# A change to a kernel

A Trainium2 kernel in raw Bass. Each change is traced through the code before it is run; then its result is given, and at the end why.

## The inputs

From the reference program:

~~~python
D_MODEL = 1024
BATCH = 1
SEQ = 512
DEPTH = 2
DEC_BATCH = 8
DEC_SEQ = 1
PAST_LEN = 1024
PAGE_SIZE = 128
HEAD_DIM = 64
H_RET = 8
H_SB = 8
RET_WIDTH = H_RET * HEAD_DIM
SB_WIDTH = H_SB * HEAD_DIM
IN0_WIDTH = 4 * RET_WIDTH + 4 * SB_WIDTH
RET_CHUNK = 128
ROPE_BASE = 10000.0
Q_BLOCK = 128
H_NSA = 16
G_NSA = 2
HPG = H_NSA // G_NSA
NSA_WIDTH = H_NSA * HEAD_DIM
KV_WIDTH = G_NSA * HEAD_DIM
IN1_SIZES = (NSA_WIDTH, KV_WIDTH, KV_WIDTH, KV_WIDTH, KV_WIDTH, KV_WIDTH, KV_WIDTH, NSA_WIDTH, 3 * H_NSA)
IN1_WIDTH = NSA_WIDTH * 2 + KV_WIDTH * 6 + 3 * H_NSA
CMP_BLOCK = 32
SEL_BLOCK = 64
TOP_N = 16
WINDOW = 512
FORCE_BONUS = 1000.0
NEG_INF = -1e30
EPS = 1e-6
kernel_name = 'hybrid_retention_stickbreak_nsa_step'
~~~

The reference program's inputs, by name, type and shape:

~~~text
x_prompt: float32 [1, 512, 1024]
x_sample: float32 [8, 1, 1024]
state_ret: float32 [8, 8, 64, 64]
cache_sb_k: float32 [80, 128, 8, 64]
cache_sb_v: float32 [80, 128, 8, 64]
cache_cmp_k: float32 [80, 128, 2, 64]
cache_cmp_v: float32 [80, 128, 2, 64]
cache_sel_k: float32 [80, 128, 2, 64]
cache_sel_v: float32 [80, 128, 2, 64]
cache_win_k: float32 [8, 512, 2, 64]
cache_win_v: float32 [8, 512, 2, 64]
page_table: int32 [8, 8]
norm0_g: float32 [1024]
w_in0: float32 [1024, 4096]
ret_gn_g: float32 [8, 64]
sb_qn_g: float32 [64]
sb_kn_g: float32 [64]
w_out0: float32 [1024, 1024]
norm1_g: float32 [1024]
w_in1: float32 [1024, 2864]
nsa_qn_g: float32 [64]
cmp_kn_g: float32 [64]
sel_kn_g: float32 [64]
win_kn_g: float32 [64]
cmp_pe: float32 [32, 64]
w_cmp_k: float32 [32, 64, 64]
w_cmp_v: float32 [32, 64, 64]
w_out1: float32 [1024, 1024]
~~~

## The kernel

This version passes the check below. Parts that the changes do not touch are left out, as marked.

~~~python
import math
from contextlib import ExitStack, contextmanager
import numpy as np
import concourse.bass as bass
from concourse import mybir
F32 = mybir.dt.float32
I32 = mybir.dt.int32
ALU = mybir.AluOpType
ACT = mybir.ActivationFunctionType
AX = mybir.AxisListType
P = 128
D = 1024
KT = D // P
SEQ = 512
NT = SEQ // P
NB = 8
# ... lines 17 to 23 left out
CH = 512
# ... lines 25 to 37 left out
SECTION = [(i + 4) % 8 for i in range(8)]
# ... lines 39 to 51 left out
NAUX = _n
def constants():
# ... lines 54 to 60 left out
    row, col = i[:, None], i[None, :]
# ... lines 62 to 82 left out
    put("half_ones", (row // DH == np.arange(2)[None, :]))
    put("mean_ones", (row // DH == col // DH) / DH)
# ... lines 85 to 99 left out
class Steps:
    def __init__(self, eng, sem):
        self.eng, self.sem, self.n, self.base = eng, sem, 0, 0
    def done(self, ins):
        ins.then_inc(self.sem, 1)
        self.n += 1
        self.eng.wait_ge(self.sem, self.base + self.n)
    @contextmanager
    def loop(self, count, steps, first=0):
        start = self.n
        with self.eng.Fori(0, count) as i:
            self.base, self.n = i * steps + start, 0
            yield i + first
# ... lines 113 to 116 left out
        self.sem, self.names, self.given = sem, names, 0
# ... lines 118 to 123 left out
def build(nc, ins, outs):
    with ExitStack() as ctx:
        def sb(name, shape, dt=F32):
            return ctx.enter_context(nc.sbuf_tensor(name, shape, dt))
        def sem(name):
            return ctx.enter_context(nc.semaphore(name))
        def dram(name, shape):
            return nc.dram_tensor(name, shape, F32, kind="Internal").ap()
        ps = ctx.enter_context(nc.psum_tensor("ps", [P, 8, CH], F32))
        z = sb("z", [P, NT + 1, W0])
        wring = sb("wring", [P, 2, KT, CH])
        xres = sb("xres", [P, NT + 1, D])
        aux = sb("consts", [P, NAUX])
        NX, NQ, NPAGES = KT * (SEQ + NB), NB * HW, 4 * HW
        arena = sb("arena", [P, NX + NQ + NPAGES])
        xnT = arena[:, 0:NX].rearrange("p (k n) -> p k n", k=KT)
        qbc = arena[:, NX:NX + NQ].rearrange("p (b c) -> p b c", b=NB)
        pages = arena[:, NX + NQ:].rearrange("p (s c) -> p s c", s=4)
        work = sb("work", [P, 3072])
        S_ret = sb("S_ret", [P, NHP, DH])
        kqT = sb("kqT", [P, 2 * NHP * NB])
        stats = sb("stats", [P, 96])
        table = sb("table", [1, NB * NPG], I32)
        def cst(name, rows=P):
            lo, hi = AT[name]
            return aux[0:rows, lo:hi]
        def flat(a):
            return a.rearrange("p a b -> p (a b)")
        xflat = flat(xres[:])
# ... lines 153 to 159 stand in the diff
        act_step, dve_step, pool_step = sem("act_step"), sem("dve_step"), sem("pool_step")
        xn_ready, xt_summed, xnT_ready = sem("xn_ready"), sem("xt_summed"), sem("xnT_ready")
        mm_done, bank_free = sem("mm_done"), sem("bank_free")
        ssq_ready, rstd_ready = sem("ssq_ready"), sem("rstd_ready")
        sq_sent, sq_spread = sem("sq_sent"), sem("sq_spread")
        sections_ready = sem("sections_ready")
        ret_staged, ret_turned, ret_T, ret_att, ret_attm, ret_kd, ret_o, ret_kv, ret_S, ret_done = (
            sem("ret_" + x) for x in ("staged", "turned", "T", "att", "attm", "kd", "o", "kv", "S", "done"))
        gn_sum, gn_rstd = sem("gn_sum"), sem("gn_rstd")
        sb_staged, sb_turned, sb_T, sb_z, sb_ln, sb_sp, sb_la, sb_masked, sb_a, sb_o, sb_mixed = (
            sem("sb_" + x) for x in ("staged", "turned", "T", "z", "ln", "sp", "la", "masked", "a", "o", "mixed"))
        ds_scores, ds_ln, ds_sp, ds_la, ds_lasum, ds_a, ds_stage, ds_o, ds_om, ds_row, ds_mixed = (
            sem("ds_" + x) for x in ("scores", "ln", "sp", "la", "lasum", "a", "stage", "o", "om", "row", "mixed"))
        rs_in, rs_turned, rs_kqT, rs_S, rs_t, rs_sum, rs_row, rs_sent, rs_back, rs_done = (
            sem("rs_" + x) for x in ("in", "turned", "kqT", "S", "t", "sum", "row", "sent", "back", "done"))
        rv_sent = sem("rv_sent")
        zeroed, zeroed_stats, rstd_x = sem("zeroed"), sem("zeroed_stats"), sem("rstd_x")
        mix_turned, mix_T, xr_loaded = sem("mix_turned"), sem("mix_T"), sem("xr_loaded")
        stored = sem("stored")
        rows = [P] * NT + [NB]
        NCHUNK0 = W0 // CH
        NC1 = -(-W1 // CH)
# ... lines 182 to 185 left out
        ckT, rk1, cvT = work[:, 0:N_CMP], work[:, 272:544], work[:, 816:1088]
        cv_s = work[:, 1088:1344]
        cv_pair = work[:, 1344:1600]
        cvT_pair = work[:, 544:672]
        q_bh, kn_bh, QT = work[:, 1664:1728], work[:, 1728:1984], work[:, 1984:2112]
        o_cmp, q_dup = work[:, 2112:2240], work[:, 2240:2368]
        kn_bg = work[0:NB * G, 2368:2624]
        small = work[:, 2624:2880]
        pick = work[0:NB * G, 2880:2960]
        prod = work[:, 2976:3040]
        q_one, p_one = work[:, 3040:3040 + HN], work[:, 272:272 + 12 * HN]
# ... lines 197 to 201 left out
        KTs = [arena[:, 6208:6720], arena[:, 6720:7232], work[:, 272:784]]
# ... lines 203 to 214 left out
        wcmp = [wring[:, u].rearrange("p k c -> p (k c)").rearrange("p (l m) -> p l m", l=CB) for u in range(2)]
        d_q, d_kv, d_g, d_o = (dram("d_q", (NB, D)), dram("d_kv", (NB, G, 4, DH)), dram("d_g", (NB, 3 * HN)), dram("d_o", (NB, D)))
# ... lines 217 to 221 left out
        cm_turned, cm_T, cmp_turned, cmp_T, cm_proj, cm_sq, cm_mean, cm_rstd, ckT_ready, cvT_ready = (
            sem("cm_" + x) for x in ("turned", "T", "p_turned", "p_T", "proj", "sq", "mean", "rstd", "ckT", "cvT"))
# ... lines 224 to 233 left out
        sk_turned, sk_T, sk_scored = (sem("sk_" + x) for x in ("turned", "T", "scored"))
        sv_loaded = [sem(f"sv_loaded{q}") for q in range(3)]
        sv_used, sv_staged, sv_T, sv_sent, sv_row = (sem("sv_" + x) for x in ("used", "staged", "T", "sent", "row"))
        def sec(t, s, r=None):
            return z[0:(r or rows[t]), t, s * HW:(s + 1) * HW]
        def quarters(a, e):
            return [(c // P * 32, c, min(c + P, e)) for c in range(a, e, P)]
        def heads(a):
            return a.rearrange("p (h d) -> p h d", d=DH)
        def bc(a, shape):
            return a.broadcast_to(shape)
        def page_group(eng, name, col, dst, sem_):
            src = ins[name].rearrange("n p g d -> n p (g d)")
# ... lines 247 to 256 left out
        tmp = work[:, 0:512]
        tmp2 = work[:, 512:1024]
        zs = work[:, 1024:1536]
        spz = work[:, 1536:2048]
        tail = work[:, 2048:2560]
        lnz = work[:, 2560:3072]
        a_st = work[:, 1536:2048].rearrange("p (j c) -> p j c", c=32)
        om = arena[:, 0:NB * HW]
        A_rs, B_rs = arena[:, NX:NX + 2048], arena[:, NX + 2048:NX + NQ]
        def by_pair(a):
            return a.rearrange("p (b a e) -> p b a e", b=NB, a=NHP)
        with nc.Block() as block:
            @block.sync
# ... lines 270 to 287 stand in the diff
                        sp.dma_start(wring[:, u], w_in0[:, :, bass.ds(i * 2 * CH + u * CH, CH)]).then_inc(w_loaded[u], 16)
                sp.wait_ge(bank_free, 5 + 5 * 7)
                sp.dma_start(d_rv, sec(NT, RV)).then_inc(rv_sent, 16)
                sp.wait_ge(rv_sent, 16)
                sp.wait_ge(ds_scores, 1)
                for u in range(2):
                    half = slice(u * DH, (u + 1) * DH)
                    sp.dma_start(by_pair(A_rs)[half], ins["state_ret"].rearrange("b (a u) d e -> u d b a e", u=2)[u]).then_inc(rs_in, 16)
                    for b in range(NB):
                        row = d_rv.rearrange("b (a u e) -> b u a e", u=2, e=DH)[b, u]
                        sp.dma_start(by_pair(B_rs)[half, b], row.partition_broadcast(DH)).then_inc(rs_in, 16)
                w_out0 = ins["w_out0"].rearrange("(k p) n -> p k n", p=P)
                for u in range(2):
                    sp.wait_ge(mm_done, 5 * (7 + u))
                    sp.dma_start(wring[:, u], w_out0[:, :, u * CH:(u + 1) * CH]).then_inc(w_loaded[u], 16)
# ... lines 303 to 323 left out
                sp.dma_start(xres[:, 0:NT, :], x_tiles).then_inc(xr_loaded, 16)
                sp.dma_start(xres[0:NB, NT, :], x_rows).then_inc(xr_loaded, 16)
                for k, name in ((18, "cache_win_k"), (19, "cache_win_v")):
                    store(outs[f"o{k}"].rearrange("b s g d -> b (s g d)")[:, 0:511 * G * DH],
                          ins[name].rearrange("b s g d -> b (s g d)")[:, G * DH:512 * G * DH])
                w_in1 = ins["w_in1"].rearrange("(k p) n -> p k n", p=P)
                for c in range(NC1):
                    n, w = 10 + c, min(CH, W1 - c * CH)
                    sp.wait_ge(mm_done, 5 * (n - 1))
                    sp.dma_start(wring[:, n % 2, :, 0:w], w_in1[:, :, c * CH:c * CH + w]).then_inc(w_loaded[n % 2], 16)
                    if c == 1:
                        sp.wait_ge(mix_turned, 5)
                        sp.wait_ge(s_table, 16)
# ... lines 337 to 343 left out
                sp.dma_start(d_q, z[0:NB, NT, Q1:Q1 + D]).then_inc(r_sent, 16)
# ... lines 345 to 349 left out
                sp.dma_start(stats[:, 0:3], d_g.rearrange("b (h x) -> (b h) x", x=3)).then_inc(r_back, 16)
                sp.dma_start(kn_bg, d_kv.rearrange("b g k e -> (b g) (k e)")).then_inc(r_back, 16)
                with sp.Fori(0, 2) as r:
# ... lines 353 to 363 left out
                for u in range(2):
                    sp.wait_ge(cm_proj, u + 1)
                    sp.dma_start(wring[:, u], w_out1[:, :, u * CH:(u + 1) * CH]).then_inc(w_loaded[u], 16)
# ... lines 367 to 375 left out
                for u in range(2):
                    cols = slice(u * CH, (u + 1) * CH)
                    for t in range(0, NT, 2):
                        sp.wait_ge(bank_free, 5 + 80 + 5 * u + t + 2)
                        store(outs["o0"].rearrange("b (t p) d -> p (b t) d", p=P)[:, t:t + 2, cols], xres[:, t:t + 2, cols])
                    sp.wait_ge(bank_free, 5 + 85 + 5 * u)
# ... lines 382 to 384 left out
            def _(pool):
                pool.dma_start(table[:], ins["page_table"].rearrange("(o b) n -> o (b n)", o=1)).then_inc(s_table, 16)
                pool.wait_ge(s_table, 16)
                pool.wait_ge(s_aux, 16)
                pool.sem_inc(page_free, 4)
                def load_pages(cache, before):
                    src = ins[cache].rearrange("n p h d -> n p (h d)")
                    with pool.Fori(0, NB * NPG // 4) as r:
                        for u in range(4):
                            pool.wait_ge(page_free, r * 4 + (before + u + 1))
# ... lines 395 to 398 left out
                with pool.Fori(0, NT) as t:
                    pool.wait_ge(ret_staged, t + 1)
                    nc.gpsimd.tensor_tensor(heads(kd), heads(qk_st[:, HW:2 * HW]),
                                            bc(cst("k_decay").unsqueeze(2), [P, H, DH]), ALU.mult).then_inc(ret_kd, 1)
                    pool.wait_ge(ret_kv, t + 1)
                load_pages("cache_sb_v", NB * NPG)
                for v, wname in enumerate(("w_cmp_k", "w_cmp_v")):
                    pool.wait_ge(mm_done, 5 * (10 + NC1 - 1 + v))
                    nc.gpsimd.memset(wring[:, v], 0.0).then_inc(wz, 1)
                    pool.wait_ge(wz, v + 1)
                    for g in range(G):
                        pool.dma_start(wcmp[v][g * DH:(g + 1) * DH, :, g * DH:(g + 1) * DH],
                                       ins[wname].rearrange("l d e -> d l e")).then_inc(wcmp_loaded[v], 16)
# ... lines 412 to 415 left out
                pool.sem_inc(n_mix, 2)
                with st.loop(HN // 2, 2 * NT) as i:
                    for t in range(NT):
                        pool.wait_ge(n_o, i * 4 + (t + 3))
                        st.done(nc.gpsimd.tensor_tensor(o3b, o3s[:, t % 2, 0:P], o3s[:, t % 2, P:2 * P], ALU.add))
                        st.done(nc.gpsimd.tensor_tensor(o3b, o3b, o3s[:, t % 2, 2 * P:3 * P], ALU.add))
# ... lines 422 to 435 left out
            tmp3 = work[:, 2048:2560]
# ... lines 437 to 450 left out
            def _(pe):
                ident = cst("ident")
                def turn(source, done_sem, ready_sem, free_sem, before, samples_ready=()):
                    for t in range(NT + 1):
                        n, r = before + t, rows[t]
                        pe.wait_ge(ready_sem, n + 1) if ready_sem is not None else None
                        if t >= 2:
                            pe.wait_ge(free_sem, n - 1)
                        if t == NT:
                            for sem_, value in samples_ready:
                                pe.wait_ge(sem_, value)
                        for k in range(KT):
# ... lines 463 to 476 stand in the diff
                        for row, a, e in quarters(0, width):
# ... lines 478 to 490 stand in the diff
                    mm = pe.transpose(ps[:, 6, j * NB:(j + 1) * NB], src, ident[0:NB, 0:NB])
                mm.then_inc(rs_turned, 1)
                pe.wait_ge(ds_sp, 1)
                pe.matmul(ps[:, 7, :], cst("tri_neg"), spz, start=True, stop=False)
                pe.matmul(ps[:, 7, :], cst("ones_neg"), tail, start=False, stop=True).then_inc(ds_la, 1)
                pe.wait_ge(bank_free, 5 + 5 * NCHUNK0)
                pe.wait_ge(zeroed, 1)
                def ret_turn(t):
                    pe.wait_ge(ret_staged, t + 1)
                    for j in range(2 * NHP):
                        mm = pe.transpose(ps[:, j // 4, (j % 4) * P:(j % 4 + 1) * P], qk_st[:, j * P:(j + 1) * P], ident)
# ... lines 502 to 525 left out
                with pe.Fori(1, NT - 1) as t:
# ... lines 527 to 536 left out
                with pe.Fori(0, NHP) as i:
                    pe.wait_ge(sb_staged, i + 1)
                    for w in range(2):
                        for t in range(NT):
                            mm = pe.transpose(ps[:, w, t * P:(t + 1) * P], xflat[:, (2 * t + w) * P:(2 * t + w + 1) * P], ident)
# ... lines 542 to 556 left out
                    def sample_page(j):
# ... lines 558 to 561 left out
                        row = j % 4 * 32
                        pe.matmul(ps[row:row + 32, 7, :], a_st[:, j, :], pages[:, j % 4, :],
# ... lines 564 to 579 left out
                            values(0)
                        sample_page(2 * j)
                        sample_page(2 * j + 1)
                    values(1)
                pe.wait_ge(ds_om, NB + 1)
                for b in range(NB):
                    mm = pe.matmul(ps[0:NB, 1, :], cst("to_row")[:, b * NB:(b + 1) * NB], om[:, b * HW:(b + 1) * HW],
                                   start=(b == 0), stop=(b == NB - 1))
                mm.then_inc(ds_row, 1)
# ... lines 589 to 603 stand in the diff
                for w in range(2):
                    with pe.Fori(0, 2) as r:
                        for t in range(4):
                            for q in range(2):
                                pe.wait_ge(cm_loaded[t][q], r * 64 + 64 * (2 * w + 1))
                                pe.wait_ge(cm_T, r * 8 + (16 * w + 2 * t + q + 1))
                                for m in range(4):
                                    mm = pe.transpose(ps[:, 5 + q, m * P:(m + 1) * P], cm_pages[t][q][:, m * P:(m + 1) * P], ident)
                                mm.then_inc(cm_turned, 1)
                    if w == 0:
                        pe.wait_ge(bank_free, 5 + 80)
                    else:
                        pe.wait_ge(cmp_T, 1)
                    for t in range(NT):
                        col = (KC, VC)[w]
                        mm = pe.transpose(ps[:, 4, t * P:(t + 1) * P], z[:, t, col:col + P], ident)
# ... lines 620 to 629 left out
                    if w == 0:
# ... lines 631 to 633 left out
                        pe.transpose(ps[:, 1, 0:P], q_dup, ident).then_inc(*marks_pe.next("r_turned"))
# ... lines 635 to 638 left out
                        for j in range(2):
                            pe.transpose(ps[:, 3, j * P:(j + 1) * P], p_imp[:, j * P:(j + 1) * P], ident)
# ... lines 641 to 643 left out
                for j in range(2):
                    pe.transpose(ps[:, 4, j * P:(j + 1) * P], cvT[:, j * P:(j + 1) * P], ident)
                pe.transpose(ps[:, 4, 2 * P:3 * P], cvT_pair, ident).then_inc(cv_turned, 1)
# ... lines 647 to 652 left out
                for w in range(2):
                    for t in range(NT):
                        col = (KS, KW)[w]
                        mm = pe.transpose(ps[:, w, t * P:(t + 1) * P], z[:, t, col:col + P], ident)
# ... lines 657 to 663 left out
                def turn_q():
                    for t in range(NT):
                        mm = pe.transpose(ps[:, 3, t * P:(t + 1) * P], q_tok[:, t * P:(t + 1) * P], ident)
# ... lines 667 to 669 left out
                for g in range(G):
                    if g == 1:
# ... lines 672 to 684 left out
                        pe.sem_inc(sv_used, 3)
# ... lines 686 to 690 left out
                    with pe.Fori(0, HPG // 2) as j:
# ... lines 692 to 716 left out
                        def s1(u):
# ... lines 718 to 722 left out
                            if u < MASK_PE:
                                mm = pe.matmul(ps[:, u % 3, t * P:N], ident, cst("causal_neg"), start=False, stop=True)
                            mm.then_inc(n_s, 1)
                        def turn_p(u):
# ... lines 727 to 729 left out
                            for s in range(t + 1):
                                mm = pe.transpose(ps[:, 4 + br, s * P:(s + 1) * P], z[:, u % 4, P_OFF + s * P:P_OFF + (s + 1) * P], ident)
                            mm.then_inc(n_t, 1)
                        def turn_c():
                            pe.wait_ge(nc_p, i + 1)
                            for t in range(NT):
                                mm = pe.transpose(ps[:, 3, t * P:(t + 1) * P], p_cmp[:, t].rearrange("p u n -> p (u n)"), ident)
# ... lines 737 to 781 left out
                for w in range(2):
                    mm = pe.transpose(ps[:, 2, w * P:(w + 1) * P], oT1[:, w], ident)
                mm.then_inc(*marks_pe.next("sv_back"))
                pe.wait_ge(n_mix, 2 + 4 * (HN // 2))
                turn(lambda t, k: z[0:rows[t], t, GATE + k * P:GATE + (k + 1) * P], mix_turned, None, mix_T, 5,
                     [marks_dve.at("sv_done")])
                for u in range(2):
                    pe.wait_ge(w_loaded[u], 16 * 9)
                    project(16 + u, u, mix_T, 5)
            @block.scalar
            def _(act):
                st = Steps(act, act_step)
                def rsqrt(a, n, sem_, value):
                    st.done(nc.scalar.activation(a, a, ACT.Ln, bias=EPS, scale=1.0 / n))
                    nc.scalar.activation(a, a, ACT.Exp, scale=-0.5).then_inc(sem_, 1)
# ... lines 797 to 820 stand in the diff
                        act.wait_ge(xnT_ready, 5)
                    for t in range(NT + 1):
                        act.wait_ge(mm_done, 5 * n + t + 1)
                        for row, a, e in (quarters(0, CH) if t == NT else [(0, 0, CH)]):
                            ins_ = nc.scalar.activation(sec(t, n)[:, a:e], ps[row:row + rows[t], t, 0:e - a],
                                                        ACT.Silu if n in (SG, RG) else ACT.Copy)
                        ins_.then_inc(bank_free, 1)
                    if n in (SQ, SK):
                        act.wait_ge(ssq_ready, n + 1)
                        rsqrt(stats[:, 0:40], DH, rstd_ready, n + 1)
# ... lines 831 to 835 left out
                def softplus_tail(src, dst, sem_):
                    st.done(nc.scalar.activation(dst, src, ACT.Abs))
                    st.done(nc.scalar.activation(dst, dst, ACT.Exp, scale=-1.0))
# ... lines 839 to 843 left out
                act.wait_ge(bank_free, 5 + 5 * NCHUNK0)
# ... lines 845 to 853 left out
                def ret_norm(t):
                    act.wait_ge(gn_sum, t + 1)
                    st.done(nc.scalar.activation(stats[:, 40:48], stats[:, 40:48], ACT.Ln, bias=EPS, scale=1.0 / DH))
                    nc.scalar.activation(stats[:, 40:48], stats[:, 40:48], ACT.Exp, scale=-0.5).then_inc(gn_rstd, 1)
# ... lines 858 to 861 left out
                with st.loop(NT - 2, 1, first=1) as t:
# ... lines 863 to 879 left out
                act.sem_inc(sb_a, 2)
                with st.loop(NHP, 2 * NBK) as i:
# ... lines 882 to 888 left out
                    for u in range(2):
                        half = slice(u * DH, (u + 1) * DH)
                        nc.scalar.activation(q_s(u)[half], ps[half, 0, :], ACT.Copy, scale=SCALE).then_inc(sb_T, 1)
# ... lines 892 to 906 left out
                act.wait_ge(w_loaded[0], 16 * 5)
                for t in range(NT + 1):
                    act.wait_ge(mix_turned, t + 1)
                    b, r = 4 + 2 * (t % 2), rows[t]
                    nc.scalar.activation(xnT[:, :, t * P:t * P + r],
                                         ps[:, b:b + 2, :].rearrange("p b (k n) -> p (b k) n", k=4)[:, :, 0:r], ACT.Copy).then_inc(mix_T, 1)
                nc.scalar.preload_act_table_set(LOG_EXP)
                norm_x(1)
                for c in range(NC1):
# ... lines 916 to 920 left out
                    for k, (a, e, f) in enumerate(parts):
                        for t in range(NT + 1):
                            act.wait_ge(mm_done, 5 * n + t + 1)
# ... lines 924 to 928 left out
                            if k == len(parts) - 1:
                                ins_.then_inc(bank_free, 1)
# ... lines 931 to 934 left out
                act.wait_ge(s_table, 16)
# ... lines 936 to 943 left out
                nc.scalar.activation(rk1, rk1, ACT.Exp, scale=-0.5).then_inc(cm_rstd, 1)
# ... lines 945 to 947 left out
                nc.scalar.activation(p_imp, p_imp, ACT.Exp, bias=stats[:, 4:5], accum_out=stats[:, 5:6]).then_inc(*marks_act.next("i_exp"))
# ... lines 949 to 963 left out
                act.sem_inc(n_p, 4)
                act.sem_inc(n_pt, 2)
                nc.scalar.activation(q_tok.rearrange("p (t c) -> p t c", t=NT), z[:, 0:NT, 0:P], ACT.Copy).then_inc(nq_staged, 1)
                act.wait_ge(nq_turned, 1)
                nc.scalar.activation(qTs, ps[:, 3, :], ACT.Copy, scale=SCALE).then_inc(nq_T, 1)
                for g in range(G):
                    if g == 1:
                        act.wait_ge(*marks_dve.at("sk_max"))
                        st.done(nc.scalar.activation(Pexp[:, 0:1024], ps[:, 0:2, :].rearrange("p a c -> p (a c)"), ACT.Exp,
                                                     bias=stats[:, 8:9], accum_out=stats[:, 12:13]))
                        st.done(nc.scalar.activation(Pexp[:, 1024:1536], ps[:, 2, :], ACT.Exp, bias=stats[:, 9:10], accum_out=stats[:, 13:14]))
                        nc.scalar.activation(stats[:, 14:16], stats[:, 6:8], ACT.Exp).then_inc(*marks_act.next("sk_exp"))
# ... lines 976 to 978 left out
                    with act.Fori(0, HPG // 2) as j:
                        i = j + g * (HPG // 2)
                        def exp(u):
# ... lines 982 to 987 left out
                            nc.scalar.activation(z[:, u % 4, P_OFF:P_OFF + N], ps[:, u % 3, 0:N], ACT.Exp, bias=nmax(u),
                                                 accum_out=dens(u)).then_inc(n_p, 1)
                        def load_window(b2):
                            win, loaded, used = (("cache_win_k", sk_loaded, sk_turned), ("cache_win_v", sv_loaded, sv_used))[g]
                            act.wait_ge(used, j * 6 + (3 * b2 + 3))
                            act.dma_start(slot1[:, 2].rearrange("p (t c) -> p t c", t=4),
                                          ins[win][bass.ds(j * 2 + b2, 1)].rearrange("b (t p) g d -> p (b t) (g d)", p=P)
# ... lines 995 to 997 left out
                        for u in range(16):
# ... lines 999 to 1016 left out
                            if u == 14:
                                act.wait_ge(nq_turned, i + 2)
                                nc.scalar.activation(qTs, ps[:, 3, :], ACT.Copy, scale=SCALE).then_inc(nq_T, 1)
                for t in range(NT + 1):
                    act.wait_ge(mix_turned, 5 + t + 1)
                    b, r = 4 + 2 * (t % 2), rows[t]
                    nc.scalar.activation(xnT[:, :, t * P:t * P + r],
                                         ps[:, b:b + 2, :].rearrange("p b (k n) -> p (b k) n", k=4)[:, :, 0:r], ACT.Copy).then_inc(mix_T, 1)
            @block.vector
            def _(dve):
                st = Steps(dve, dve_step)
                TT, TS, STT, RED = (nc.vector.tensor_tensor, nc.vector.tensor_scalar,
                                    nc.vector.scalar_tensor_tensor, nc.vector.tensor_reduce)
# ... lines 1030 to 1044 stand in the diff
                st.done(nc.vector.memset(qBD[0:DH, :, 1, :], 0.0))
                nc.vector.memset(qBD[DH:P, :, 0, :], 0.0).then_inc(zeroed, 1)
                dve.wait_ge(xt_summed, 5)
                def head_norm(n, gain):
                    dve.wait_ge(bank_free, 5 + 5 * (n + 1))
                    for t in range(NT + 1):
                        r = rows[t]
                        st.done(TT(tmp[0:r], sec(t, n), sec(t, n), ALU.mult))
                        red = RED(stats[0:r, 8 * t:8 * t + 8], heads(tmp[0:r]), AX.X, ALU.add)
# ... lines 1054 to 1058 left out
                    for t in reversed(range(NT + 1)):
                        r = rows[t]
                        st.done(TT(heads(sec(t, n)), heads(sec(t, n)), bc(stats[0:r, 8 * t:8 * t + 8].unsqueeze(2), [r, H, DH]), ALU.mult))
                        mul = TT(heads(sec(t, n)), heads(sec(t, n)), bc(cst(gain, r).unsqueeze(1), [r, H, DH]), ALU.mult)
# ... lines 1063 to 1067 left out
                dve.wait_ge(s_aux, 16)
# ... lines 1069 to 1071 left out
                with st.loop(NB * NPG // 4, 4) as r:
                    for u in range(4):
# ... lines 1074 to 1076 left out
                        st.done(RED(zs[:, bass.ds(r * 4 * H + u * H, H)], heads(tmp), AX.X, ALU.add))
                TS(zs, zs, SCALE, None, ALU.mult).then_inc(ds_scores, 1)
                dve.wait_ge(ds_scores, 1)
                def rotate(n, value):
                    dve.wait_ge(bank_free, 5 + 5 * (n + 1))
                    hf = DH // 2
                    for t in range(NT + 1):
                        r = rows[t]
                        x = heads(sec(t, n))
                        cos = bc(cst("cosine", r)[:, t * DH:(t + 1) * DH].unsqueeze(1), [r, H, DH])
                        sin = cst("sine", r)[:, t * DH:(t + 1) * DH]
                        st.done(TT(heads(tmp[0:r]), x, cos, ALU.mult))
                        st.done(TT(heads(tmp2[0:r])[:, :, 0:hf], x[:, :, hf:DH], bc(sin[:, 0:hf].unsqueeze(1), [r, H, hf]), ALU.mult))
                        st.done(TT(heads(tmp2[0:r])[:, :, hf:DH], x[:, :, 0:hf], bc(sin[:, hf:DH].unsqueeze(1), [r, H, hf]), ALU.mult))
                        add = TT(sec(t, n), tmp[0:r], tmp2[0:r], ALU.add)
                        if t < NT:
                            st.done(add)
                        else:
                            add.then_inc(sections_ready, 1)
# ... lines 1096 to 1099 left out
                st.done(STT(spz, zs, 0.0, lnz, ALU.max, ALU.add))
                pg = lambda a, j: a.rearrange("p (b j h) -> p b j h", b=NB, j=NPG)[:, :, j, :]
                st.done(nc.vector.memset(pg(tail, NPG - 1), 0.0))
                for j in reversed(range(NPG - 1)):
                    add = TT(pg(tail, j), pg(tail, j + 1), pg(spz, j + 1), ALU.add)
                    if j:
                        st.done(add)
                    else:
                        add.then_inc(ds_sp, 1)
                def group_norm(o, r, gate, n, sem_, wait=None):
                    mean, var = stats[0:r, 48:56], stats[0:r, 40:48]
                    st.done(RED(mean, heads(o), AX.X, ALU.add))
                    st.done(TS(mean, mean, 1.0 / DH, None, ALU.mult))
                    st.done(TT(heads(o), heads(o), bc(mean.unsqueeze(2), [r, H, DH]), ALU.subtract))
                    st.done(TT(tmp[0:r], o, o, ALU.mult))
                    RED(var, heads(tmp[0:r]), AX.X, ALU.add).then_inc(gn_sum, 1)
# ... lines 1116 to 1123 left out
                st.done(TT(by_pair(B_rs), by_pair(B_rs), bc(kq[:, 1].unsqueeze(3), [P, NB, NHP, DH]), ALU.mult))
                st.done(TT(by_pair(A_rs), by_pair(A_rs), bc(cst("gamma").unsqueeze(1).unsqueeze(3), [P, NB, NHP, DH]), ALU.mult))
                STT(A_rs, B_rs, SCALE, A_rs, ALU.mult, ALU.add).then_inc(rs_S, 1)
                dve.wait_ge(rs_S, 1)
                TT(by_pair(B_rs), by_pair(A_rs), bc(kq[:, 0].unsqueeze(3), [P, NB, NHP, DH]), ALU.mult).then_inc(rs_t, 1)
                dve.wait_ge(ds_la, 1)
                TT(zs, zs, ps[:, 7, :], ALU.add).then_inc(ds_lasum, 1)
                dve.wait_ge(bank_free, 5 + 5 * NCHUNK0)
# ... lines 1132 to 1135 left out
                def ret_out(t):
                    dve.wait_ge(ret_o, t + 1)
                    st.done(TT(heads(o_tmp), heads(ps[:, 4, :]), bc(cst("q_decay").unsqueeze(2), [P, H, DH]), ALU.mult))
                    st.done(TT(S_ret[:], S_ret[:], bc(cst("chunk_decay").unsqueeze(2), [P, NHP, DH]), ALU.mult))
                    dve.wait_ge(ret_kv, t + 1)
                    kv = ps[:, 5, :].rearrange("p (a c) -> p a c", a=NHP)
                    st.done(TT(S_ret[0:DH], S_ret[0:DH], kv[0:DH, :, 0:DH], ALU.add))
                    TT(S_ret[DH:P], S_ret[DH:P], kv[DH:P, :, DH:P], ALU.add).then_inc(ret_S, 1)
# ... lines 1144 to 1149 left out
                with st.loop(NT - 2, 9, first=1) as t:
# ... lines 1151 to 1160 left out
                dve.sem_inc(sb_sp, 2)
                dve.sem_inc(sb_mixed, 2)
                dve.sem_inc(ds_om, 1)
                with st.loop(NHP, NBK) as i:
                    def softplus(j):
# ... lines 1166 to 1168 left out
                        st.done(STT(sp_s(h2, s), ps[:, 2 + j % 2, 0:N], 0.0, (tmp, tmp2)[j % 2][:, 0:N], ALU.max, ALU.add))
# ... lines 1170 to 1178 left out
                    for j, (h2, s) in enumerate(blocks):
# ... lines 1180 to 1182 left out
                            own_columns(0)
                        dve.wait_ge(sb_la, i * NBK + (j + 1))
                        TT(ps[:, 4 + j % 2, 0:P], ps[:, 4 + j % 2, 0:P], cst("strict_neg"), ALU.add).then_inc(sb_masked, 1)
                        if j == 5:
                            mix(0)
                    mix(1)
                    own_columns(1)
                dve.wait_ge(rs_back, 32)
# ... lines 1191 to 1207 stand in the diff
                    st.done(TT(tmp3[0:r, 0:n * DH], x, x, ALU.mult))
                    return RED(stats[0:r, col:col + n], heads(tmp3[0:r, 0:n * DH]), AX.X, ALU.add)
                def scaled(a, t, col, n, gain):
                    r = rows[t]
                    x = heads(z[0:r, t, a:a + n * DH])
                    st.done(TT(x, x, bc(stats[0:r, col:col + n].unsqueeze(2), [r, n, DH]), ALU.mult))
                    return TT(x, x, bc(cst(gain, r).unsqueeze(1), [r, n, DH]), ALU.mult)
                st.done(nc.vector.memset(stats[:], 1.0))
                for c in range(2):
                    dve.wait_ge(bank_free, 5 + 5 * (11 + c))
                    for t in range(NT + 1):
                        red = squares(c * CH, t, 16 * t + 8 * c, 8)
# ... lines 1220 to 1228 left out
                dve.wait_ge(bank_free, 5 + 5 * 14)
# ... lines 1230 to 1238 left out
                dve.wait_ge(bank_free, 5 + 80)
                dve.sem_inc(heads_ready, 1)
                dve.sem_inc(cm_T, 2)
                for w in range(2):
                    if w == 1:
                        dve.wait_ge(cm_proj, 1)
                    with dve.Fori(0, NB) as b:
                        for q in range(2):
                            dve.wait_ge(cm_turned, b * 2 + (16 * w + q + 1))
                            TT(kcT[:, :, bass.ds(b * NCB + q * NPB, NPB)].rearrange("p l n -> p n l"),
                               ps[:, 5 + q, :].rearrange("p (n l) -> p n l", l=CB),
                               bc(cst("pe").unsqueeze(1), [P, NPB, CB]), ALU.add).then_inc(cm_T, 1)
                    dve.wait_ge(cmp_turned, w + 1)
                    TT(kcT[:, :, NB * NCB:N_CMP].rearrange("p l n -> p n l"), ps[:, 4, :].rearrange("p (n l) -> p n l", l=CB),
                       bc(cst("pe").unsqueeze(1), [P, NPB, CB]), ALU.add).then_inc(cmp_T, 1)
                    if w == 0:
# ... lines 1255 to 1266 left out
                        for v in range(2):
                            st.done(TT(prod, q_bh, kn_bh[:, 2 * v * DH:(2 * v + 1) * DH], ALU.mult))
                            red = RED(stats[:, 6 + v:7 + v], prod, AX.X, ALU.add)
                            st.done(red) if v == 0 else red.then_inc(*marks_dve.next("r_kn"))
                        dve.wait_ge(*marks_pe.at("i_s"))
                        st.done(TT(p_imp, ps[:, 2, 0:NB * NCB], cst("cmp_own"), ALU.add))
                        RED(stats[:, 4:5], p_imp, AX.X, ALU.max, negate=True).then_inc(*marks_dve.next("i_max"))
                        dve.wait_ge(*marks_act.at("i_exp"))
                        st.done(nc.vector.reciprocal(stats[:, 5:6], stats[:, 5:6]))
                        TS(p_imp, p_imp, stats[:, 5:6], None, ALU.mult).then_inc(*marks_dve.next("i_p"))
                        dve.wait_ge(*marks_pe.at("i_sum"))
                        imp, least, hit, last, neg = pick[:, 0:16], pick[:, 16:17], pick[:, 32:48], pick[:, 17:18], pick[:, 64:80]
                        st.done(RED(imp, ps[0:NB * G, 0, 0:NB * NCB].rearrange("p (b k r) -> p k b r", b=NB, r=2), AX.XY, ALU.add))
# ... lines 1280 to 1288 left out
                nc.vector.tensor_copy(pair[:, :, 0:NPB], bc(cvT[:, NB * NCB:N_CMP].unsqueeze(1), [P, 2, NPB])).then_inc(cvT_ready, 1)
# ... lines 1290 to 1300 left out
                dve.sem_inc(sk_turned, 3)
# ... lines 1302 to 1313 left out
                dve.sem_inc(n_o, 2)
                dve.sem_inc(n_t, 4)
                dve.sem_inc(n_av, 4)
                dve.sem_inc(sk_T, 1)
                dve.sem_inc(sv_T, 1)
                dve.sem_inc(sk_scored, 1)
                for g in range(G):
                    if g == 1:
# ... lines 1322 to 1327 left out
                        TT(stats[:, 6:8], stats[:, 6:8], stats[:, 8:10], ALU.add).then_inc(*marks_dve.next("sk_max"))
# ... lines 1329 to 1334 left out
                    with st.loop(HPG // 2, 5 + (16 - MASK_PE) + 4 * 2) as j:
# ... lines 1336 to 1361 left out
                        def cmp_max():
# ... lines 1363 to 1366 left out
                            TT(pc, pc, bc(cs.unsqueeze(3), [P, NT, 2, NPB]), ALU.subtract).then_inc(nc_max, 1)
                        def cmp_weights():
# ... lines 1369 to 1372 left out
                            TT(pc, pc, bc(cst("cmp_one").rearrange("p (t n) -> p t n", t=NT).unsqueeze(2), [P, NT, 2, NPB]), ALU.mult).then_inc(nc_p, 1)
# ... lines 1374 to 1379 left out
                        def combine(t):
# ... lines 1381 to 1386 left out
                            TT(o3s[:, t % 2].rearrange("p (x d) -> p x d", x=6), ps[:, 6 + t % 2, 0:3 * P].rearrange("p (x d) -> p x d", x=6),
                               bc(c.unsqueeze(2), [P, 6, DH]), ALU.mult).then_inc(n_o, 1)
# ... lines 1389 to 1419 left out
                for w in range(2):
                    add = STT(q_bh, r3[:, w + 1, :], stats[:, w + 1:w + 2], q_bh, ALU.mult, ALU.add)
                    st.done(add) if w == 0 else add.then_inc(*marks_dve.next("sv_sum"))
# ... lines 1423 to 1444 left out
    for layer in (0, 1):
# ... lines 1446 to 1453 left out
def kernel(**inputs):
# ... lines 1455 to 1460 left out
    ins = {k: nc.dram_tensor(k, a.shape, mybir.dt.from_np(a.dtype), kind="ExternalInput").ap() for k, a in arrays.items()}
# ... lines 1462 to 1465 left out
~~~

## The check

Each version is built for the chip and then run in the instruction-level simulator with its race detector on. The run must end, and the outputs must be finite and agree with the reference within bounds. A version can fail by a data race, a semaphore race, a deadlock, NaN or inf, wrong values, a read of memory that it has not written, or a refusal by the build. The simulator fills memory that was never written with NaN and refuses most reads of bytes that still belong to an earlier tile.

## Change 1, to the kernel above

~~~diff
--- before.py
+++ after.py
@@ -153,7 +153,8 @@
         d_sq = dram("d_sq", (NB, HW))
         d_rv = dram("d_rv", (NB, HW))
         d_ro = dram("d_ro", (2, NB, NHP, DH))
-        s_first, s_aux, s_x, s_table = sem("first_loaded"), sem("aux_loaded"), sem("x_loaded"), sem("table_loaded")
+        s_first, s_aux, s_table, w_first = sem("first_loaded"), sem("aux_loaded"), sem("table_loaded"), sem("w_first_loaded")
+        s_x = [sem(f"x_loaded{t}") for t in range(NT + 1)]
         w_loaded = [sem("w_loaded0"), sem("w_loaded1")]
         page_loaded = [sem(f"page_loaded{i}") for i in range(4)]
         page_free = sem("page_free")
@@ -270,18 +271,23 @@
             def _(sp):
                 x_tiles = ins["x_prompt"].rearrange("b (t p) d -> p (b t) d", p=P)
                 x_rows = ins["x_sample"].rearrange("b s d -> (b s) d")
-                sp.dma_start(xres[:, 0:NT, :], x_tiles).then_inc(s_x, 16)
-                sp.dma_start(xres[0:NB, NT, :], x_rows).then_inc(s_x, 16)
+                w_in0 = ins["w_in0"].rearrange("(k p) n -> p k n", p=P)
                 first = AT["gain_in0"][1]
+                c0 = SECTION[0] * CH
+                sp.dma_start(xres[:, 0:1, :], x_tiles[:, 0:1]).then_inc(s_x[0], 16)
                 sp.dma_start(aux[:, 0:first], ins["aux"][:, 0:first]).then_inc(s_first, 16)
-                w_in0 = ins["w_in0"].rearrange("(k p) n -> p k n", p=P)
-                for n in range(4):
+                sp.dma_start(wring[:, 0, 0:KT // 2], w_in0[:, 0:KT // 2, c0:c0 + CH]).then_inc(w_first, 16)
+                sp.dma_start(xres[:, 1:2, :], x_tiles[:, 1:2]).then_inc(s_x[1], 16)
+                sp.dma_start(wring[:, 0, KT // 2:KT], w_in0[:, KT // 2:KT, c0:c0 + CH]).then_inc(w_loaded[0], 16)
+                for t in range(2, NT):
+                    sp.dma_start(xres[:, t:t + 1, :], x_tiles[:, t:t + 1]).then_inc(s_x[t], 16)
+                sp.dma_start(xres[0:NB, NT, :], x_rows).then_inc(s_x[NT], 16)
+                sp.dma_start(aux[:, first:NAUX], ins["aux"][:, first:NAUX]).then_inc(s_aux, 16)
+                for n in range(1, 4):
                     if n >= 2:
                         sp.wait_ge(mm_done, 5 * (n - 1))
                     c = SECTION[n] * CH
                     sp.dma_start(wring[:, n % 2], w_in0[:, :, c:c + CH]).then_inc(w_loaded[n % 2], 16)
-                    if n == 0:
-                        sp.dma_start(aux[:, first:NAUX], ins["aux"][:, first:NAUX]).then_inc(s_aux, 16)
                 with sp.Fori(0, 2) as i:
                     for u in range(2):
                         sp.wait_ge(mm_done, 10 * i + 5 * (3 + u))
@@ -463,14 +469,27 @@
                             b = 4 + 2 * (t % 2) + k // 4
                             mm = pe.transpose(ps[:, b, (k % 4) * P:(k % 4) * P + r], source(t, k), ident[0:r, 0:r])
                         mm.then_inc(done_sem, 1)
-                def project(n, slot, turned, before, width=CH):
-                    for t in range(NT):
-                        pe.wait_ge(turned, before + t + 1)
-                        pe.wait_ge(bank_free, n * 5 + (t + 1))
-                        for k in range(KT):
-                            mm = pe.matmul(ps[:, t, 0:width], xnT[:, k, t * P:(t + 1) * P], wring[:, slot, k, 0:width],
-                                           start=(k == 0), stop=(k == KT - 1))
-                        mm.then_inc(mm_done, 1)
+                def by_token(k, t):
+                    return xnT[:, k, t * P:(t + 1) * P]
+                def turn_x(layer, t):
+                    n, r = 5 * layer + t, rows[t]
+                    pe.wait_ge(xn_ready, n + 1)
+                    if n:
+                        pe.wait_ge(xnT_ready, n)
+                    for k in range(KT):
+                        mm = pe.transpose(ps[:, 6 + k // 4, (k % 4) * P:(k % 4) * P + r],
+                                          work[0:r, (t % 2) * D + k * P:(t % 2) * D + (k + 1) * P], ident[0:r, 0:r])
+                    mm.then_inc(xt_summed, 1)
+                def project_tile(n, slot, t, turned, before, width=CH, lhs=by_token, halfway=None):
+                    pe.wait_ge(turned, before + (t + 1))
+                    pe.wait_ge(bank_free, n * 5 + (t + 1))
+                    for k in range(KT):
+                        if halfway is not None and k == KT // 2:
+                            halfway()
+                        mm = pe.matmul(ps[:, t, 0:width], lhs(k, t), wring[:, slot, k, 0:width],
+                                       start=(k == 0), stop=(k == KT - 1))
+                    mm.then_inc(mm_done, 1)
+                def project_rows(n, slot, turned, before, width=CH):
                     pe.wait_ge(turned, before + NT + 1)
                     pe.wait_ge(bank_free, n * 5 + (NT + 1))
                     for k in range(KT):
@@ -478,13 +497,23 @@
                             mm = pe.matmul(ps[row:row + NB, NT, 0:e - a], xnT[:, k, SEQ:SEQ + NB], wring[:, slot, k, a:e],
                                            start=(k == 0), stop=(k == KT - 1))
                     mm.then_inc(mm_done, 1)
+                def project(n, slot, turned, before, width=CH, lhs=by_token):
+                    for t in range(NT):
+                        project_tile(n, slot, t, turned, before, width, lhs)
+                    project_rows(n, slot, turned, before, width)
+                def second_half():
+                    pe.wait_ge(w_loaded[0], 16)
+                    turn_x(0, 1)
                 pe.wait_ge(s_first, 16)
-                turn(lambda t, k: work[0:rows[t], (t % 2) * D + k * P:(t % 2) * D + (k + 1) * P],
-                     xt_summed, xn_ready, xnT_ready, 0)
-                with pe.Fori(0, NCHUNK0 // 2) as i:
-                    for u in range(2):
-                        pe.wait_ge(w_loaded[u], i * 16 + 16)
-                        project(i * 2 + u, u, xnT_ready, 0)
+                turn_x(0, 0)
+                pe.wait_ge(w_first, 16)
+                for t in range(NT):
+                    project_tile(0, 0, t, xnT_ready, 0,
+                                 halfway=(second_half, lambda: turn_x(0, 2), lambda: turn_x(0, 3), lambda: turn_x(0, 4))[t])
+                project_rows(0, 0, xnT_ready, 0)
+                for n in range(1, NCHUNK0):
+                    pe.wait_ge(w_loaded[n % 2], 16 * (n // 2 + 1))
+                    project(n, n % 2, xnT_ready, 0)
                 pe.wait_ge(sections_ready, 4)
                 for j in range(2 * NHP):
                     src = z[0:NB, NT, RQ * HW + j * P:RQ * HW + (j + 1) * P]
@@ -589,15 +618,24 @@
                 pe.wait_ge(sb_mixed, H + 2)
                 turn(lambda t, k: z[0:rows[t], t, ((RG if k < 4 else SG) * HW + (k % 4) * P):((RG if k < 4 else SG) * HW + (k % 4 + 1) * P)],
                      mix_turned, None, mix_T, 0, [(ds_mixed, 1), (rs_done, 1)])
-                for u in range(2):
-                    pe.wait_ge(w_loaded[u], 16 * 5)
-                    project(NCHUNK0 + u, u, mix_T, 0)
-                turn(lambda t, k: work[0:rows[t], (t % 2) * D + k * P:(t % 2) * D + (k + 1) * P],
-                     xt_summed, xn_ready, xnT_ready, 5)
-                with pe.Fori(0, 2) as i:
-                    for u in range(2):
-                        pe.wait_ge(w_loaded[u], i * 16 + 16 * 6)
-                        project(i * 2 + (10 + u), u, xnT_ready, 5)
+                pe.wait_ge(w_loaded[0], 16 * 5)
+                project(NCHUNK0, 0, mix_T, 0)
+                pe.wait_ge(w_loaded[1], 16 * 5)
+                for t in range(NT):
+                    project_tile(NCHUNK0 + 1, 1, t, mix_T, 0)
+                    if t:
+                        turn_x(1, t - 1)
+                project_rows(NCHUNK0 + 1, 1, mix_T, 0)
+                pe.wait_ge(w_loaded[0], 16 * 6)
+                project_tile(10, 0, 0, xnT_ready, 5)
+                turn_x(1, NT - 1)
+                turn_x(1, NT)
+                for t in range(1, NT):
+                    project_tile(10, 0, t, xnT_ready, 5)
+                project_rows(10, 0, xnT_ready, 5)
+                for n in range(11, 14):
+                    pe.wait_ge(w_loaded[n % 2], 16 * (n // 2 + 1))
+                    project(n, n % 2, xnT_ready, 5)
                 for u in range(2):
                     pe.wait_ge(w_loaded[u], 16 * 8)
                     project(14 + u, u, xnT_ready, 5, (CH, W1 - 5 * CH)[u])
@@ -797,24 +835,23 @@
                     act.wait_ge(sem_, value)
                 def norm_x(layer):
                     for t in range(NT + 1):
-                        r = rows[t]
+                        r, n = rows[t], 5 * layer + t
                         if layer == 1:
                             act.wait_ge(bank_free, 5 + 45 + t + 1)
-                        st.done(nc.scalar.activation(work[0:r, 2 * D:3 * D], xres[0:r, t, :], ACT.Square,
-                                                     accum_out=stats[0:r, 80 + t:81 + t]))
-                    rsqrt(stats[:, 80:85], D, rstd_x, layer + 1)
-                    for t in range(NT + 1):
-                        r, n = rows[t], 5 * layer + t
+                        else:
+                            act.wait_ge(s_x[t], 16)
+                        rstd = stats[0:r, 80 + t:81 + t]
+                        st.done(nc.scalar.activation(work[0:r, 2 * D:3 * D], xres[0:r, t, :], ACT.Square, accum_out=rstd))
+                        rsqrt(rstd, D, rstd_x, n + 1)
                         if t >= 2:
                             act.wait_ge(xt_summed, n - 1)
                         nc.scalar.activation(work[0:r, (t % 2) * D:(t % 2 + 1) * D], xres[0:r, t, :], ACT.Copy,
-                                             scale=stats[0:r, 80 + t:81 + t]).then_inc(xn_ready, 1)
+                                             scale=rstd).then_inc(xn_ready, 1)
                 LOG_EXP = "natural_log_exp_and_others"
                 nc.scalar.preload_act_table_set(LOG_EXP)
-                act.wait_ge(s_x, 32)
                 act.wait_ge(zeroed_stats, 1)
+                act.sem_inc(bank_free, 5)
                 norm_x(0)
-                act.sem_inc(bank_free, 5)
                 for n in range(NCHUNK0):
                     if n == 0:
                         act.wait_ge(xn_ready, 5)
@@ -1030,15 +1067,14 @@
                 nc.vector.memset(stats[:], 1.0).then_inc(zeroed_stats, 1)
                 dve.wait_ge(zeroed_stats, 1)
                 dve.wait_ge(s_first, 16)
-                def turned_x(layer):
+                def turned_x(layer, t):
                     gain = cst(f"gain_in{layer}")
-                    for t in range(NT + 1):
-                        r, n = rows[t], 5 * layer + t
-                        dve.wait_ge(xt_summed, n + 1)
-                        b = 4 + 2 * (t % 2)
-                        TT(xnT[:, :, t * P:t * P + r], ps[:, b:b + 2, :].rearrange("p b (k n) -> p (b k) n", k=4)[:, :, 0:r],
-                           bc(gain.unsqueeze(2), [P, KT, r]), ALU.mult).then_inc(xnT_ready, 1)
-                turned_x(0)
+                    r, n = rows[t], 5 * layer + t
+                    dve.wait_ge(xt_summed, n + 1)
+                    TT(xnT[:, :, t * P:t * P + r], ps[:, 6:8, :].rearrange("p b (k n) -> p (b k) n", k=4)[:, :, 0:r],
+                       bc(gain.unsqueeze(2), [P, KT, r]), ALU.mult).then_inc(xnT_ready, 1)
+                for t in range(NT + 1):
+                    turned_x(0, t)
                 st.done(nc.vector.memset(S_ret[:], 0.0))
                 dve.sem_inc(ret_S, 1)
                 dve.wait_ge(xn_ready, 5)
@@ -1191,17 +1227,23 @@
                 group_norm(B_rs[0:NB, 0:HW], NB, sec(NT, RG).rearrange("p (a c) -> p a c", a=1), NT + 1, rs_done)
                 dve.wait_ge(ds_row, 1)
                 TT(sec(NT, SG), sec(NT, SG), ps[0:NB, 1, :], ALU.mult).then_inc(ds_mixed, 1)
+                def add_tile(n, u, t):
+                    dve.wait_ge(mm_done, 5 * n + t + 1)
+                    for row, a, e in (quarters(0, CH) if t == NT else [(0, 0, CH)]):
+                        x = xres[0:rows[t], t, u * CH + a:u * CH + e]
+                        add = TT(x, x, ps[row:row + rows[t], t, 0:e - a], ALU.add)
+                    add.then_inc(bank_free, 1)
                 def add_residual(n, u):
                     for t in range(NT + 1):
-                        dve.wait_ge(mm_done, 5 * n + t + 1)
-                        for row, a, e in (quarters(0, CH) if t == NT else [(0, 0, CH)]):
-                            x = xres[0:rows[t], t, u * CH + a:u * CH + e]
-                            add = TT(x, x, ps[row:row + rows[t], t, 0:e - a], ALU.add)
-                        add.then_inc(bank_free, 1)
+                        add_tile(n, u, t)
                 dve.wait_ge(xr_loaded, 32)
-                for u in range(2):
-                    add_residual(NCHUNK0 + u, u)
-                turned_x(1)
+                add_residual(NCHUNK0, 0)
+                for t in range(NT + 1):
+                    add_tile(NCHUNK0 + 1, 1, t)
+                    if 2 <= t + 1 <= NT:
+                        turned_x(1, t - 1)
+                turned_x(1, NT - 1)
+                turned_x(1, NT)
                 def squares(a, t, col, n):
                     r = rows[t]
                     x = z[0:r, t, a:a + n * DH]
~~~

### Trace

1. Hunks, in order.
   - Declarations: `s_x` becomes five semaphores and `w_first` is new.
   - Sync queue: x arrives one tile at a time. Chunk 0 of `wring` slot 0 arrives in two halves, on `w_first` and `w_loaded[0]`. The `aux` tail moves later, and the chunk loop starts at n=1.
   - PE helpers: `turn_x` uses banks 6 and 7 only. `project` splits into `project_tile` and `project_rows`.
   - PE layer 0: the transposes of x go inside chunk 0's matmul groups, and the chunk loop is unrolled.
   - PE layer 1: the transposes of x go between the tiles of chunks 9 and 10.
   - Scalar: `norm_x` computes rstd per tile, and `sem_inc(bank_free, 5)` moves ahead of it.
   - Vector: `turned_x` takes one tile, and the residual adds interleave with it.

2. Do the load counts still match? `w_loaded[0]` gets 16 from chunk 0's second half and 32 after chunk 2. `w_loaded[1]` gets 16 after chunk 1. PE waits `16 * (n // 2 + 1)`: n=1 gives 16, n=2 gives 32, n=7 gives 64. Chunks 8 and 9 wait 80. Chunk 10 waits 96, n=11 gives 96, and n=12 and n=13 give 112. Chunk 14 waits 128. All agree.
   The load of chunk 2 waits `mm_done` 5, which comes after PE has waited both `w_first` 16 and `w_loaded[0]` 16. So no two in-flight DMAs share a count, and the overwrite of slot 0 follows both halves.

3. Are the halves read only after they land? `pe.wait_ge(w_first, 16)` precedes k=0..3. At k=4 of tile 0, `second_half` waits `w_loaded[0]` 16. Tiles 1 to 3 come later on the same queue. The column base `c0 = SECTION[0] * CH` is what n=0 used before. Closed.

4. Does `norm_x(0)` read landed x and written stats? Tile t waits `s_x[t]` 16, one DMA per semaphore. `zeroed_stats` 1 is waited before the loop. `Square` accumulates into column 80+t and `st.done` waits for it. `rsqrt` then does Ln with a wait, and Exp with `rstd_x`, awaited at n+1. The values are 1..5 and then 6..10, one increment each, so the same-engine read of rstd as `scale` is ordered. The scratch at 2D:3D is rewritten only after the previous Square's wait. Rows beyond 0:8 are not touched for tile 4.

5. Layer 0 by hand.
   - `turn_x(0,0)` needs `xn_ready` 1 and writes banks 6 and 7. Vector raises `xnT_ready` to 1.
   - Tile 0 waits `xnT_ready` 1 and `bank_free` 1. The early `sem_inc` of 5 supplies the latter.
   - Its midpoint runs `turn_x(0,1)`: `xn_ready` 2, `xnT_ready` 1.
   - Tile 1 waits `xnT_ready` 2, and its midpoint runs `turn_x(0,2)`, needing `xn_ready` 3. Scalar's t=2 waits `xt_summed` 1, which has been met.
   - Tile 3 waits 4, and its midpoint runs `turn_x(0,4)`: `xn_ready` 5, `xnT_ready` 4. Scalar's t=4 waits `xt_summed` 3, raised in tile 1.
   - `project_rows` waits 5. Scalar's evacuation waits `xnT_ready` 5, which needs no evacuation of chunk 0.
   No cycle appears.

6. Do transposes inside an open accumulation group spoil it? Tile t accumulates in bank t (0..3), while the transposes write banks 6 and 7. The Trainium skill's PSUM page says `first_mm` clears bits only in the bank its output lies in. The open sum is untouched.
   Banks 6 and 7 are single-buffered. `pe.wait_ge(xnT_ready, n)` makes PE wait for Vector's read of the previous tile before rewriting them, so there is neither an overwrite nor a bank collision there.

7. What else uses banks 6 and 7 next? The `rs_turned` transposes into bank 6 come after `project_rows` waited `xnT_ready` 5. Before layer 1 the mix `turn` puts tiles 1 and 3 in banks 6 and 7, read by Scalar. `project(NCHUNK0, ...)` waits `mix_T` up to 5 before any `turn_x(1, ...)`, which also frees bank 4 for the rows. Later, the compression transposes into bank 6 follow a wait for `xnT_ready` 10 in chunk 10's rows. Closed.

8. Layer 1 across engines. PE does chunk 9 tile 0 (`mm_done` 46), then tile 1, then `turn_x(1,0)`, needing `xn_ready` 6 and `xnT_ready` 5.
   - Scalar's t=0 waits `bank_free` 51, which Vector raises in `add_tile(9,1,0)` after `mm_done` 46.
   - Vector: add 0; add 1, turned 0; add 2, turned 1; add 3, turned 2; add 4; turned 3; turned 4.
   - PE tile 2, then `turn_x(1,1)`: `xn_ready` 7 from `bank_free` 52, `xnT_ready` 6 from turned 0, which needs `xt_summed` 6. Met.
   - PE tile 3, then `turn_x(1,2)`: `xn_ready` 8 needs `bank_free` 53 and `xt_summed` 6. `xnT_ready` 7 is met by turned 1.
   - The rows of chunk 9 need `bank_free` 50 and give `mm_done` 50.
   - Chunk 10 tile 0 needs `xnT_ready` 6 and `bank_free` 51; its weights were issued at `mm_done` 45.
   - `turn_x(1,3)`: `xn_ready` 9 from `bank_free` 54, `xnT_ready` 8 from turned 2, which follows add 3.
   - `turn_x(1,4)`: `bank_free` 55 from add 4, `xt_summed` 8, `xnT_ready` 9.
   Every wait is met.

9. Is `xnT` overwritten while chunk 9 still reads the mixed activations from it? `turned_x(1,0)` writes columns 0:128 after `xt_summed` 6, raised by a transpose queued behind chunk 9 tiles 0 and 1. The TensorE page states that matmuls complete in program order, so those reads are over. Tile 1's columns change after the transpose behind tile 2, and tile 2's after the one behind tile 3. Tiles 3 and 4 follow `project_rows`. Chunk 10 tile 0 reads columns 0:128 only, after 6. Closed.

10. Does `work` get overwritten too early in layer 1? Slot 0 is now written after `bank_free` 51 rather than 55. The printed Vector users of `tmp` precede the adds on that queue, and PE's printed reads of layer 0's data in `work` precede the mix turn. Scalar reads `xres` tile t after both halves are added. Slot reuse at t=2 waits `xt_summed` 6, and at t=4 waits 8. The stores in lines 303 to 323 are left out, so they cannot be inspected.

11. Can `bank_free` be met by mixed increments? Scalar supplies 45 first and Vector supplies 46..55. Scalar resumes with chunk 10 only after waiting 55 in `norm_x(1)`. The counts stay unambiguous. The later `memset(stats)` follows `turned_x(1, NT)`, hence `xn_ready` 10.

12. Constants and names: `ident` and `gain_in0` lie in the `s_first` part, and the tail is still signalled by `s_aux`, awaited by Vector well before `gain_in1`. No printed line still uses `s_x` as a scalar. Five more semaphores are added; the total cannot be formed from the printed lines. The remaining calls of `project` and `turn` fit their signatures, and `halfway` lambdas hold constants.

13. Nothing found fails. The riskiest new access is `turned_x(1, t)` writing `xnT` while chunk 9 is still in progress. It is closed by `dve.wait_ge(xt_summed, n + 1)`, with `turn_x(1, t - 1)` placed after `project_tile(NCHUNK0 + 1, 1, t, mix_T, 0)`. The forecast is a pass, with residual doubt in left-out lines.

Verdict before the run: it passes the check (chance of passing: 90 in 100).

### Result

The version passed the check. It also gave the right result on a Trainium2 chip.

## Why change 1 passed

A near version deadlocked:

~~~text
DeadlockException: Deadlock detected!
simulate(): machine quiescent with 31 timeline(s) still parked — deadlock:
  core 0 I-1895: parked on SemWait { wait: SyncWait { sync_type: semaphore, id: 123, ant_name: Some("bank_free"), wait_mode: sem_ge_imm, wait_value: Some(1), wait_reg: None }, receive_overhead_ns: 29 }
  core 0 I-4896: parked on SemWait { wait: SyncWait { sync_type: semaphore, id: 120, ant_name: Some("xt_summed"), wait_mode: sem_ge_imm, wait_value: Some(2), wait_reg: None }, receive_overhead_ns: 8 }
[cut]
~~~

From that version to this one:

~~~diff
--- before.py
+++ after.py
@@ -851,6 +851,6 @@
                 nc.scalar.preload_act_table_set(LOG_EXP)
                 act.wait_ge(zeroed_stats, 1)
+                act.sem_inc(bank_free, 5)
                 norm_x(0)
-                act.sem_inc(bank_free, 5)
                 for n in range(NCHUNK0):
                     if n == 0:
~~~

The place most likely to break is the start of layer 0. `project_tile` runs `pe.wait_ge(bank_free, n * 5 + (t + 1))` before its midpoint, and that midpoint (`second_half`) is what calls `turn_x(0, 1)`.

Scalar's `norm_x(0)` reaches t=3 and runs `act.wait_ge(xt_summed, n - 1)`, which is 2. `xt_summed` gets its first increment from `turn_x(0, 0)` and its second from `turn_x(0, 1)`. So `norm_x(0)` cannot finish until PE has passed `bank_free` 1. The line that keeps this right is `act.sem_inc(bank_free, 5)`, placed before `norm_x(0)`.

In the near version that increment stood after `norm_x(0)`. Its message shows waits with these two values: `bank_free` 1 (I-1895) and `xt_summed` 2 (I-4896). The message names no engines. In the code the first can only be PE's. The second fits Scalar at t=3 and also Vector, whose `turned_x(0, 1)` runs `dve.wait_ge(xt_summed, n + 1)` with value 2; by the code both are parked there, and the printed lines do not tell which of them I-4896 is. The other parked timelines are likely waiting behind these.

The old kernel could leave the increment late because `turn` transposed all five tiles before any `project`. The deciding rule comes from the code: each engine runs its own stream in order, and the increment lay behind the wait that needed it. The message fits it, and moving that one line removed the deadlock.

The trace in hindsight. The forecast was right. Step 5 decided it: it says of `bank_free` 1 that "The early `sem_inc` of 5 supplies the latter", and it places `turn_x(0,1)` at tile 0's midpoint. It gives Scalar's waits at t=2 and t=4 but skips t=3, whose wait for `xt_summed` 2 is where Scalar parks in the near version.

The recount agrees: chunk 10 waits `w_loaded[0]` 96, Scalar in layer 1 waits `bank_free` 51 to 55, and chunk 10's rows wait `xnT_ready` 10.

Step 10 (stores) and step 12 (`ident` inside the `s_first` part, semaphore total) leaned on left-out lines. The pass settles these for the check, and the chip's right result agrees.

To carry over. When transposes move from before a matmul chunk into it, list the waits the chunk meets before each moved transpose, and check that no increment they need stands, on another engine, behind a wait for that same transpose. Walk every trip, including the first that needs the moved one.
